# A change to a kernel

A Trainium2 kernel in Tile. Each change is traced through the code before it is run; then its result is given, and at the end why.

## The inputs

From the reference program:

~~~python
D_MODEL = 1024
BATCH = 1
SEQ = 512
DEPTH = 1
MIX_WIDTH = D_MODEL
CONV_CH = MIX_WIDTH // 2
RWKV_CH = MIX_WIDTH - CONV_CH
RWKV_HEAD = 64
RWKV_HEADS = RWKV_CH // RWKV_HEAD
CONV_WIDTH = 31
LORA_W = 64
LORA_A = 64
LORA_G = 128
RWKV_PROJ = 3 * RWKV_CH + LORA_W + LORA_A + LORA_G
IN_PROJ = 2 * CONV_CH + RWKV_PROJ
RWKV_SPLITS = [RWKV_CH, 2 * RWKV_CH, 3 * RWKV_CH, 3 * RWKV_CH + LORA_W, 3 * RWKV_CH + LORA_W + LORA_A]
PEER_HEADS = 8
PEER_NKEYS = 128
PEER_EXPERTS = PEER_NKEYS * PEER_NKEYS
PEER_DQ = 256
PEER_TOPK = 16
PEER_CHUNK = 128
RMS_EPS = 1e-6
LN_EPS = 1e-5
GN_EPS = 64e-5
F32 = jnp.float32
DEPTH_2 = 2
N_A = DEPTH_2 // 2
N_B = DEPTH_2 - N_A
DIFF_HEADS = 8
DIFF_HEAD_DIM = 64
DIFF_V_DIM = 2 * DIFF_HEAD_DIM
DIFF_QK_WIDTH = DIFF_HEADS * 2 * DIFF_HEAD_DIM
DIFF_V_WIDTH = DIFF_HEADS * DIFF_V_DIM
MLA_HEADS = 8
MLA_NOPE = 128
MLA_ROPE = 64
MLA_V = 128
Q_LORA = 384
KV_LORA = 256
D_FF = 4 * D_MODEL
ROPE_THETA = 10000.0
EPS = 1e-6
SUBLN_EPS = 1e-5
def setup_inputs(seed=0):
    out = dict(first_inputs(seed))
    for name, value in second_inputs(seed + 1).items():
        if name != "x":
            out[name + "_2"] = value
    return out
def setup_inputs(seed=0):
    import zlib
    import numpy as np
    out = dict(_drawn_inputs(seed))
    spreads = {}
    factors = {'norm_mix_g': 4.313,
     'conv_ln_w': 4.015,
     'conv_ln_b': 3.507,
     'rwkv_a0': 3.829,
     'rwkv_k_k': 2.708,
     'rwkv_k_a': 2.687,
     'rwkv_gn_w': 7.374,
     'rwkv_gn_b': 3.138,
     'norm_ffn_g': 8.0,
     'attn_norm_g_2': 3.04,
     'lambda_q2_2': 8.0,
     'lambda_k2_2': 6.97,
     'subln_g_2': 4.493,
     'kv_in_norm_g_2': 8.0,
     'kv_norm_g_2': 8.0,
     'q_norm_g_2': 8.0,
     'mlp_norm_g_2': 2.766,
     'final_norm_g_2': 8.018,
     'lambda_q1_2': 6.306,
     'lambda_k1_2': 3.106}
    for name, (base, spread) in spreads.items():
        noise = np.random.default_rng([zlib.crc32(name.encode()), seed]).standard_normal(out[name].shape)
        drawn = base * np.exp(spread * noise) if base else spread * noise
        out[name] = __import__('jax').numpy.asarray(drawn.astype(out[name].dtype))
    for name, factor in factors.items():
        out[name] = (out[name] * factor).astype(out[name].dtype)
    return out
~~~

## The kernel

This version passes the check below. Parts that the changes do not touch are left out, as marked.

~~~python
import math
from contextlib import ExitStack
import numpy as np
import concourse.bass as bass
import concourse.tile as tile
from concourse import mybir
F32 = mybir.dt.float32
F32R = mybir.dt.float32r
BF16 = mybir.dt.bfloat16
I32 = mybir.dt.int32
U32 = mybir.dt.uint32
AF = mybir.ActivationFunctionType
OP = mybir.AluOpType
AX = mybir.AxisListType
PSUM = bass.MemoryType.PSUM
P = 128
S = 512
D = 1024
NT = S // P
CH = 32
EPS = 1e-6
LN_EPS = 1e-5
GN_EPS = 64e-5
# ... lines 24 to 28 left out
def _tables():
    f32 = np.float32
    i = np.arange(P)
    s, t = i[:, None], i[None, :]
    ident = np.eye(P)
    u, w = (i % 32)[:, None], np.arange(32)[None, :]
    near = (u // 16) == (w // 16)
    strict = 1.0 * (u < w)
    incl = 1.0 * (u <= w)
    ndt = -1.0 * (near & (u < w))
    nd = -1.0 * (near & (w < u))
# ... lines 40 to 49 stand in the diff
    cos, sin = np.cos(ang), np.sin(ang)
# ... lines 51 to 58 stand in the diff
ROFF = {}
_o = 0
for _n, _l in ROWS:
    ROFF[_n] = _o
# ... lines 63 to 69 stand in the diff
    COFF[_n] = _o
    _o += _l
NCOLS = _o
def _kcols(w, nc):
    k, n = w.shape
    return w.reshape(k // P, P, n // nc, nc).transpose(2, 1, 0, 3).reshape(n // nc, P, (k // P) * nc)
def _krows(w, kb, nc=512):
    k, n = w.shape
    return w.reshape(k // P // kb, kb, P, n // nc, nc).transpose(3, 0, 2, 1, 4).reshape(-1, P, kb * nc)
def pack(i):
    i = {k: np.asarray(v) for k, v in i.items()}
    a = {}
    cst, rope = _tables()
    a['cst'], a['rope'] = cst, rope
    a['x'] = i['x'].reshape(NT, P, D)
    a['rows'] = np.concatenate([i[n].reshape(-1) for n, _ in ROWS])
    cols = []
    for n, l in COLS:
        v = i[n].reshape(-1)
        if n == 'conv_dw_w':
# ... lines 90 to 92 left out
    a['cols'] = np.concatenate(cols, 1)
# ... lines 94 to 117 left out
    return {k: np.ascontiguousarray(v) for k, v in a.items()}
class K:
    def __init__(self, tc, A, out):
        self.tc, self.nc, self.A, self.out = tc, tc.nc, A, out
    def mark(self, label):
        pass
    def col(self, name, j, n=1):
        o = COFF[name] + j
        return self.cols[:, o:o + n]
    def row_bc(self, tile_ap, name, off, n):
        r = self.A['rows']
        self.nc.sync.dma_start(tile_ap, bass.AP(tensor=r.tensor, offset=r.offset + ROFF[name] + off, ap=[[0, P], [1, n]]))
    def rsqrt(self, a, n, sm):
        nc = self.nc
        y = sm.tile([P, n], F32, name="rsq_y", tag=f"rsq_y{n}")
        i = sm.tile([P, n], I32, name="rsq_i", tag=f"rsq_i{n}")
        t = sm.tile([P, n], F32, name="rsq_t", tag=f"rsq_t{n}")
        nc.vector.tensor_scalar(i, a.bitcast(I32), 1, None, op0=OP.logical_shift_right)
# ... lines 136 to 144 stand in the diff
        ss = sm.tile([P, 1], F32, name="rms_ss", tag="rms_ss")
        nc.scalar.activation(scratch, x, AF.Square, accum_out=ss)
        nc.vector.tensor_scalar(ss, ss, 1.0 / n, eps, op0=OP.mult, op1=OP.add)
        return self.rsqrt(ss, 1, sm)
    def split(self, src, hi, lo):
        self.nc.scalar.activation(hi, src, AF.Copy)
        if lo is not None:
            self.nc.vector.tensor_tensor(lo, src, hi.bitcast(F32), op=OP.subtract)
# ... lines 153 to 162 left out
    def mmx(self, out, l, r, start, stop):
        mm = self.nc.tensor.matmul
        if l[1] is None:
# ... lines 166 to 172 left out
        return tuple(None if z is None else z[ix] for z in parts)
    def to_T(self, src, dst, nk, off, ps_pool=None, tag="B"):
        nc = self.nc
        for k0 in range(0, nk, 4):
            n = min(4, nk - k0)
            ps = (ps_pool or self.psB).tile([P, 4, P], F32, name="tps", tag=tag)
            for k in range(n):
                nc.tensor.transpose(ps[:, k, :], src[:, (k0 + k) * P:(k0 + k + 1) * P], self.ident)
            hi, lo = self.at(dst, slice(None), slice(k0, k0 + n), slice(off, off + P))
            self.split(ps[:, :n, :], hi, lo)
    def act_tile(self, pool, nk, N, tag, parts=True):
# ... lines 184 to 187 left out
    def rows_proj(self, tiles, act, nk, w, ns, nc_, kb, sink, w0=0):
        nkp = nk // kb
        A_ = slice(None)
        for n in ns:
            accs = [self.psA.tile([P, 512], F32, name="acc", tag="A") for _ in tiles]
            for kp in range(nkp):
                wt = self.wload(self.A[w][n * nkp + kp + w0], kb * nc_, act[1] is not None)
                for j in range(len(tiles)):
                    for k in range(kb):
                        kk = kp * kb + k
                        self.mmx(accs[j][:, :nc_], self.at(act, A_, kk, slice(j * P, (j + 1) * P)),
                                 self.at(wt, A_, slice(k * nc_, (k + 1) * nc_)), kk == 0, kk == nk - 1)
            for j, t in enumerate(tiles):
                sink(j, t, n, accs[j][:, :nc_])
    def cols_proj(self, N, act, nk, w, pieces, nc_, sink):
        per = nc_ // P
        A_ = slice(None)
        for pc in pieces:
            wt = self.wload(self.A[w][pc], nk * nc_, act[1] is not None)
            for i in range(per):
                ps = self.psA.tile([P, 512], F32, name="acc", tag="A")
                for k in range(nk):
                    sl = slice(k * nc_ + i * P, k * nc_ + (i + 1) * P)
                    self.mmx(ps[:, :N], self.at(wt, A_, sl), self.at(act, A_, k), k == 0, k == nk - 1)
                sink(pc * per + i, ps[:, :N])
    def setup(self, ctx):
        tc, nc, A = self.tc, self.nc, self.A
        cp = self.cpool = ctx.enter_context(tc.tile_pool(name="consts", bufs=1))
        self.psA = ctx.enter_context(tc.tile_pool(name="psA", bufs=3, space=PSUM))
        self.psB = ctx.enter_context(tc.tile_pool(name="psB", bufs=3, space=PSUM))
        self.psV = ctx.enter_context(tc.tile_pool(name="psV", bufs=1, space=PSUM))
# ... lines 219 to 232 stand in the diff
        nc = self.nc
        sc = pool.tile([P, 8, 32], F32, name="silu_c")
        sg = pool.tile([P, 8], F32, name="sig_c")
        nc.vector.memset(sc, 0.0)
        c = self.col('c', 0, 8)
        nc.scalar.activation(sg, c, AF.Sigmoid)
        nc.vector.tensor_tensor(sc[:, :, 0], sg, c, op=OP.mult)
        self.silu_c = sc
    def ada_round(self, pool, r, sinks):
        nc = self.nc
        ps = self.psA.tile([P, 512], F32, name="ada_ps", tag="A")
        rows = pool.tile([P, 512], F32, name="ada_rows", bufs=1)
        nc.gpsimd.memset(rows, 0.0)
        for j in range(4):
            nc.sync.dma_start(rows[32 * j:32 * j + 1], self.A['ada_b'][4 * r + j:4 * r + j + 1])
        for j in range(4):
            n = 4 * r + j
            for kp in range(4):
                w, _ = self.wload(self.A['ada_w'][4 * n + kp], 1024, False)
                for k in range(2):
                    kk = 2 * kp + k
# ... lines 254 to 259 stand in the diff
            sinks[j](b)
    def affine_sinks(self, a, b, g):
        nc = self.nc
        def sh(h):
            return lambda ps: nc.scalar.activation(b[:, h * 512:(h + 1) * 512], ps, AF.Copy)
        def sc(h):
            sl = slice(h * 512, (h + 1) * 512)
            return lambda ps: nc.vector.scalar_tensor_tensor(a[:, sl], ps, 1.0, g[:, sl], op0=OP.add, op1=OP.mult)
        return [sh(0), sh(1), sc(0), sc(1)]
    def copy_sinks(self, b):
        return [(lambda ps, h=h: self.nc.scalar.activation(b[:, h * 512:(h + 1) * 512], ps, AF.Copy)) for h in range(2)]
    def s1_setup(self, ctx):
        tc, nc, A = self.tc, self.nc, self.A
        pool = lambda n, b=1: ctx.enter_context(tc.tile_pool(name=n, bufs=b))
        self.wpool, self.nraw = pool("w1"), 4
        self.small = pool("small1", 2)
        bp = self.bpool = pool("bc")
# ... lines 277 to 279 left out
        self.gt_mix = bp.tile([P, D], F32, name="gt_mix")
# ... lines 281 to 286 left out
        self.X = bp.tile([P, 4, 64], F32, name="X")
        nc.gpsimd.memset(self.X, 0.0)
        self.carry = bp.tile([P, 14], F32, name="carry")
        nc.gpsimd.memset(self.carry, 0.0)
        self.tail = bp.tile([P, 4, TAPS - 1], F32, name="tail")
        nc.gpsimd.memset(self.tail, 0.0)
        self.omka = bp.tile([P, 4], F32, name="omka")
        nc.vector.tensor_scalar(self.omka, self.col('rwkv_k_a', 0, 4), -1.0, 1.0, op0=OP.mult, op1=OP.add)
        self.ommu = bp.tile([P, 14], F32, name="ommu")
        nc.vector.tensor_scalar(self.ommu, self.col('rwkv_mu', 0, 14), -1.0, 1.0, op0=OP.mult, op1=OP.add)
# ... lines 297 to 303 stand in the diff
    def s1_loads(self):
        nc, A = self.nc, self.A
        self.row_bc(self.a_ffn, 'norm_ffn_g', 0, D)
        self.row_bc(self.gnw, 'rwkv_gn_w', 0, 512)
        self.row_bc(self.gnb, 'rwkv_gn_b', 0, 512)
        nc.sync.dma_start(self.lora, A['lora'])
        nc.sync.dma_start(self.g2, A['g2'])
    def norm_mod(self, x, a, b, u, scr):
# ... lines 312 to 330 stand in the diff
        xs = gp.tile([P, 14, N], F32, name="xs")
        cv = gp.tile([P, 4, TAPS - 1 + N], F32, name="cv")
        nc.vector.tensor_copy(cv[:, :, :TAPS - 1], self.tail)
        gates = {}
        def sink(oc, ps):
            if oc >= 8:
                j = oc - 8
                pc = pool.tile([P, 1 + N], F32, name="pc", bufs=2)
                nc.vector.tensor_copy(pc[:, 0:1], self.carry[:, j:j + 1])
                nc.scalar.activation(pc[:, 1:], ps, AF.Copy)
                d = pool.tile([P, N], F32, name="dsh", bufs=2)
                nc.scalar.activation(d, ps, AF.Copy, scale=self.ommu[:, j:j + 1])
                nc.vector.tensor_copy(self.carry[:, j:j + 1], pc[:, N:])
                nc.vector.scalar_tensor_tensor(xs[:, j, :], pc[:, :N], self.col('rwkv_mu', j), d, op0=OP.mult, op1=OP.add)
                if j == 12:
                    nc.scalar.activation(xs[0:64, 12, :], xs[0:64, 12, :], AF.Tanh)
# ... lines 347 to 353 stand in the diff
        order = [20, 21] + list(range(8, 20)) + [4, 0, 5, 1, 6, 2, 7, 3]
        self.cols_proj(N, act, 8, 'w_in', order, P, sink)
        nc.vector.tensor_copy(self.tail, cv[:, :, N:])
        return xs, cv
    def s1_out(self, mix, tiles, act):
        nc, pool = self.nc, self.op
        xt = [pool.tile([P, D], F32, name="x1t", tag="x", bufs=2) for _ in tiles]
        for j, t in enumerate(tiles):
            nc.sync.dma_start(xt[j], self.A['x'][t])
        def sink(j, t, n, ps):
            sl = slice(n * 512, (n + 1) * 512)
            tmp = pool.tile([P, 512], F32, name="mo_t", bufs=1)
            nc.vector.tensor_tensor(tmp, ps, self.gt_mix[:, sl], op=OP.mult)
            nc.vector.tensor_tensor(xt[j][:, sl], xt[j][:, sl], tmp, op=OP.add)
        self.rows_proj(tiles, mix, 8, 'w_out', range(2), 512, 2, sink)
        for j, t in enumerate(tiles):
            nc.sync.dma_start(self.x1d[t], xt[j])
            u = pool.tile([P, D], F32, name="u2t", tag="u", bufs=1)
            self.norm_mod(xt[j], self.a_ffn, self.b_ffn, u, u)
            nc.sync.dma_start(self.u2d[t], u)
            self.to_T(u, act, 8, j * P, self.psA, "A")
    def rwkv(self, xs, mix, off):
        nc, pool, psB = self.nc, self.rp, self.psB
        r, k, v = xs[:, 0:4, :], xs[:, 4:8, :], xs[:, 8:12, :]
        TT, TS, STT, ACT, MM = nc.vector.tensor_tensor, nc.vector.tensor_scalar, nc.vector.scalar_tensor_tensor, nc.scalar.activation, nc.tensor.matmul
        HS = [slice(64 * h, 64 * h + 64) for h in range(2)]
        CS = [slice(32 * c, 32 * c + 32) for c in range(4)]
        PR = range(4)
        def arr(tag, *shape):
            return pool.tile([P] + list(shape or (4, P)), F32, name=tag, tag=tag)
        def bank(name, *shape):
# ... lines 385 to 391 stand in the diff
                MM(ps[:, p, :], self.lora[HS[half], p * P:(p + 1) * P], xs[HS[half], 12, :], start=True, stop=True)
            for p in PR:
# ... lines 394 to 407 stand in the diff
        w = arr("w", 4, 4, CH + 1)
        nc.gpsimd.memset(w[:, :, :, 0:1], 1.0)
        clc = cl.rearrange("p a (c s) -> p a c s", s=CH)
        for p in PR:
            ACT(w[:, p, :, 1:], clc[:, p], AF.Exp, scale=-DEC)
        winv = arr("W0")
        ACT(winv, cl, AF.Exp, scale=DEC)
        AR = arr("AR", 4, 2, P)
        for p in PR:
            TT(AR[:, p, 0].rearrange("q (c s) -> q c s", s=CH), kk[:, p].rearrange("q (c s) -> q c s", s=CH), w[:, p, :, :CH], op=OP.mult)
        t4 = arr("W3")
        for p in PR:
            ACT(t4[:, p, :], a[:, p, :], AF.Identity, scale=self.col('rwkv_k_a', p), bias=self.omka[:, p:p + 1])
        TT(kk, kk, a, op=OP.mult)
        beta = kk
        TT(beta, kk, winv, op=OP.mult)
        TT(k, k, t4, op=OP.mult)
        kap = winv
        TT(kap, k, winv, op=OP.mult)
        for p in PR:
            TT(AR[:, p, 1].rearrange("q (c s) -> q c s", s=CH), r[:, p].rearrange("q (c s) -> q c s", s=CH), w[:, p, :, 1:], op=OP.mult)
        rk = arr("W1")
        TT(rk, r, k, op=OP.mult)
        LM = arr("LM", 2, 4, 2, CH)
        S0 = arr("S0", 2, 4, CH)
        NF = arr("NF", 2, 4, 2, CH)
        BM = arr("BM", 2, 4, 96)
# ... lines 435 to 437 left out
        for h, hs in enumerate(HS):
# ... lines 439 to 443 left out
            pf = bank("pf", 4, CH)
# ... lines 445 to 457 left out
        for src, dst, sc in ((v, KV[:, 1], 1.0), (kap, KV[:, 0], 1.0), (AR, RHS[:, :, :, 0:64], -1.0), (beta, BM[:, :, :, 0:64], 1.0)):
# ... lines 459 to 519 left out
        XH = pool.tile([P, 4, 4, 64], F32, name="XH", tag="XH", bufs=1)
        i64 = bc4(cst(C_I64, 64), 64)
        X = self.X
        for c, cs in enumerate(CS):
            ps = bank("gps", 4, 96)
            for p in PR:
                for h, hs in enumerate(HS):
                    MM(ps[hs, p, :], TA[cs, h, p, 0:64], BM[cs, h, p], start=True, stop=True)
            TT(GT[:, c], ps[:, :, 0:64], i64, op=OP.add)
            TT(RT[:, c], ps[:, :, 64:], AR[:, :, 1, cs], op=OP.add)
            xp = bank("xp", 4, 64)
            for p in PR:
                for h, hs in enumerate(HS):
                    MM(xp[hs, p, :], KT[cs, p, hs], VT[cs, p, hs], start=p == 0, stop=False)
                    MM(xp[hs, p, :], BM[cs, h, p, 0:64], TA[cs, h, p, 64:], start=False, stop=False)
            for p in PR:
                for h, hs in enumerate(HS):
                    MM(xp[hs, p, :], GT[hs, c, p], X[hs, p], start=False, stop=p == 3)
            TT(XH[:, c], xp, w[:, :, c, CH:].to_broadcast([P, 4, 64]), op=OP.mult)
            X = XH[:, c]
        for h in range(2):
            ps = bank("yi", 4, 64)
            each(h, lambda p, cs: (
                MM(ps[cs, p, :], LM[cs, h, p, 1], VT[cs, p, HS[h]], start=True, stop=False),
                MM(ps[cs, p, :], BM[cs, h, p, 64:], TA[cs, h, p, 64:], start=False, stop=True)))
            ACT(yi[:, h], ps, AF.Copy)
        y = arr("W2", 4, 2, 64)
        for h, hs in enumerate(HS):
            ps = bank("yp", 4, 64)
            for c, cs in enumerate(CS):
                Xc = XH[:, c - 1] if c else self.X
                for p in PR:
                    MM(ps[cs, p, :], RT[hs, c, p], Xc[hs, p], start=True, stop=True)
# ... lines 553 to 571 stand in the diff
        for p in PR:
            MM(bp[:, 2 * p:2 * p + 2], rk[:, p, :], self.rkc[:, p, :], start=True, stop=True)
        bon = self.small.tile([P, 8], F32, name="bon")
        nc.vector.tensor_copy(bon, bp[:, :8])
        bv = arr("W0", 4, 2, 64)
        TT(bv, VT.rearrange("p a (h i) -> p a h i", i=64),
           bon.rearrange("p (a h) -> p a h", h=2)[:, :, :, None].to_broadcast([P, 4, 2, 64]), op=OP.mult)
        TT(y, y, bv.rearrange("p a h i -> p (a h i)"), op=OP.add)
        gp = bank("g_ps", 512)
        MM(gp, xs[:, 13, :], self.g2, start=True, stop=True)
        TT(y, y, gp, op=OP.mult)
        self.to_T(y, self.at(mix, slice(None), slice(4, 8)), 4, off)
    def conv(self, cv, mix, N):
        nc, pool = self.nc, self.ip
        TT, ACT, MM = nc.vector.tensor_tensor, nc.scalar.activation, nc.tensor.matmul
        acc = pool.tile([P, 4, N], F32, name="cacc")
        for j in range(4):
            o = COFF['conv_dw_w'] + TAPS * j
            nc.vector.tensor_scalar(acc[:, j, :], cv[:, j, 0:N], self.cols[:, o:o + 1], self.col('conv_dw_b', j),
                                    op0=OP.mult, op1=OP.add)
            for w in range(1, TAPS):
                nc.vector.scalar_tensor_tensor(acc[:, j, :], cv[:, j, w:w + N], self.cols[:, o + w:o + w + 1],
                                               acc[:, j, :], op0=OP.mult, op1=OP.add)
        mean = self.psB.tile([P, 512], F32, name="cmean", tag="B")
        for j in range(4):
            MM(mean[:, :N], self.ones, acc[:, j, :], start=j == 0, stop=j == 3)
# ... lines 598 to 600 left out
        sq = mix[0][:, 0:4, :]
        ACT(sq, acc, AF.Square)
        var = self.psB.tile([P, 512], F32, name="cvar", tag="B")
        for j in range(4):
            MM(var[:, :N], self.ones, sq[:, j, :], start=j == 0, stop=j == 3)
        rs = pool.tile([P, N], F32, name="crs", tag="cms")
        nc.vector.tensor_scalar(rs, var[:, :N], 1.0 / 512, LN_EPS, op0=OP.mult, op1=OP.add)
        ACT(rs, rs, AF.Sqrt)
        nc.vector.reciprocal(rs, rs)
        TT(acc, acc, rs[:, None, :].to_broadcast([P, 4, N]), op=OP.mult)
        for j in range(4):
            ACT(mix[0][:, j, :], acc[:, j, :], AF.Silu, scale=self.col('conv_ln_w', j), bias=self.col('conv_ln_b', j))
    def peer_setup(self, ctx):
        tc, nc = self.tc, self.nc
        self.gp = ctx.enter_context(tc.tile_pool(name="gather", bufs=1, side="right"))
        self.psmall = ctx.enter_context(tc.tile_pool(name="psmall", bufs=1, side="right"))
        self.gt_ffn = self.gp.tile([P, D], F32, name="gt_ffn")
# ... lines 618 to 623 left out
        vec.max_index(i[:, 8:16], v[:, 8:16], s)
    def route(self, act, tiles):
        nc, A, pool = self.nc, self.A, self.op
        TT, TS = nc.vector.tensor_tensor, nc.vector.tensor_scalar
        G = len(tiles)
        N = G * P
        v16 = [pool.tile([P, 8, 2, 16], F32, name="v16", tag=f"v16{j}") for j in range(G)]
# ... lines 631 to 641 stand in the diff
                nc.tensor.matmul(ps2[:, j, :], qT[:, j * P:(j + 1) * P], sk, start=True, stop=True)
            sc = pool.tile([P, G, P], F32, name="sc", bufs=2)
            nc.scalar.activation(sc, ps2[:, :G], AF.Copy)
            for j in range(G):
                self.top16(sc[:, j, :], v16[j][:, h, c, :], i16[j][:, h, c, :])
                if c == 0:
# ... lines 648 to 692 stand in the diff
        z = self.small.tile([P, 8], F32, name="gz")
        nc.vector.tensor_reduce(z, gate, op=OP.add, axis=AX.X)
# ... lines 695 to 701 stand in the diff
    def gather(self, table, idx_col):
        g = self.gp.tile([P, D], F32, name="gath", bufs=5)
        self.nc.gpsimd.indirect_dma_start(out=g, out_offset=None, in_=self.A[table],
                                          in_offset=bass.IndirectOffsetOnAxis(ap=idx_col, axis=0))
        return g
    def peer(self, t, gate, idx, idxT):
        nc = self.nc
# ... lines 709 to 715 stand in the diff
            nc.vector.scalar_tensor_tensor(scr, g, 1.0, u, op0=OP.mult, op1=OP.mult, accum_out=hc[:, s:s + 1])
        nc.scalar.activation(hc, hc, AF.Gelu)
        TT(hc, hc, gate, op=OP.mult)
        ps = self.psV.tile([P, 2, 512], F32, name="pv")
        nc.tensor.transpose(ps[:, 0, :P], hc, self.ident)
        aT = self.gp.tile([P, 4, 32], F32, name="aT", bufs=1)
        nc.scalar.activation(aT, ps[:, 0, :P].rearrange("p (q j) -> p q j", q=4), AF.Copy)
        for r in range(4):
            win = self.gp.tile([P, 4, 8, 32], F32, name="win", bufs=1)
# ... lines 725 to 735 left out
        x = self.gp.tile([P, D], F32, name="xo", tag="gath", bufs=5)
        nc.sync.dma_start(x, self.x1d[t])
        fg = self.gp.tile([P, D], F32, name="fing", tag="u2", bufs=1)
        for n in range(2):
            sl = slice(n * 512, (n + 1) * 512)
            tmp = self.gp.tile([P, 512], F32, name="po_t", tag="win", bufs=1)
            TT(tmp, ps[:, n, :], self.gt_ffn[:, sl], op=OP.mult)
            TT(x[:, sl], x[:, sl], tmp, op=OP.add)
        rstd = self.rms_rstd(x, D, EPS, fg, self.psmall)
        self.row_bc(fg, 'final_g', 0, D)
        nc.vector.scalar_tensor_tensor(x, x, rstd, fg, op0=OP.mult, op1=OP.mult)
        nc.sync.dma_start(self.x2d[t], x)
    def b2_setup(self, ctx):
        tc, nc = self.tc, self.nc
        self.wpool, self.nraw = ctx.enter_context(tc.tile_pool(name="w2", bufs=1)), 3
        self.small = ctx.enter_context(tc.tile_pool(name="small2", bufs=2))
        bp = self.b2c = ctx.enter_context(tc.tile_pool(name="b2c", bufs=1))
# ... lines 753 to 759 left out
        self.caus = bp.tile([P, P], BF16, name="caus")
# ... lines 761 to 771 left out
        self.sg = bp.tile([P, P], F32, name="sg")
# ... lines 773 to 792 left out
    def norm_T(self, pool, tiles, gname, goff, tag="act"):
        nc = self.nc
        N = len(tiles) * P
# ... lines 796 to 798 left out
        for j, t in enumerate(tiles):
            x = self.h[t]
            hn = pool.tile([P, D], F32, name="hn", bufs=2)
            rstd = self.rms_rstd(x, D, EPS, hn)
# ... lines 803 to 805 left out
    def rot(self, pool, ps, t, nh, out):
        nc = self.nc
        TT = nc.vector.tensor_tensor
# ... lines 809 to 816 left out
        TT(o, o, q, op=OP.add)
    def add_sink(self, j, t, n, ps):
        sl = slice(n * 512, (n + 1) * 512)
# ... lines 820 to 831 left out
        ps = self.psB.tile([P, 4, P], F32, name="aT_ps", tag="B")
# ... lines 833 to 838 left out
    def diff_attn(self, pool, tiles):
        nc = self.nc
        N = len(tiles) * P
        TT, TS, STT, ACT, MM = nc.vector.tensor_tensor, nc.vector.tensor_scalar, nc.vector.scalar_tensor_tensor, nc.scalar.activation, nc.tensor.matmul
# ... lines 843 to 845 left out
        def sink(j, t, n, ps):
# ... lines 847 to 854 left out
            dst, off = (qT, j * P) if n < 2 else (kT, t * P)
# ... lines 856 to 860 left out
        for j, t in enumerate(tiles):
            nk = (t + 1) * P
            o = pool.tile([P, 8, P], F32, name="o", tag="hn", bufs=2)
            pp = pool.tile([P, 2, 2, nk], F32, name="pp", tag="pq")
            for h in range(8):
                p = pp[:, h % 2]
                z = self.small.tile([P, 2], F32, name="z", bufs=4)
                for c in range(2):
                    cs = slice(64 * c, 64 * c + 64)
# ... lines 870 to 880 left out
            sq = pool.tile([P, 8, P], F32, name="o2", tag="hn", bufs=2)
# ... lines 882 to 885 left out
            rs = self.rsqrt(ss, 8, self.small)
# ... lines 887 to 890 left out
    def mlp(self, pool, tiles, l):
        nc = self.nc
        N = len(tiles) * P
        act = self.norm_T(pool, tiles, 'mlp_norm_g_2', l * D)
        for b in range(4):
            hT = self.act_tile(pool, 8, N, "big")
# ... lines 897 to 905 left out
    def rms_rows(self, pool, ps, n, g, out):
        scr = pool.tile([P, 512], F32, name="rr_s", tag="rot_t")
        rstd = self.rms_rstd(ps, n, EPS, scr[:, :n])
        self.nc.vector.scalar_tensor_tensor(out, ps, rstd, g, op0=OP.mult, op1=OP.mult)
    def mla(self, pool, tiles):
        nc = self.nc
        N = len(tiles) * P
        TS, ACT, MM = nc.vector.tensor_scalar, nc.scalar.activation, nc.tensor.matmul
        t0 = tiles[0] * P
        act = self.norm_T(pool, tiles, 'kv_in_norm_g_2', 0)
        cT = self.act_tile(pool, 2, N, "pq")
# ... lines 917 to 932 left out
        qcT = self.act_tile(pool, 3, N, "pq")
# ... lines 934 to 950 left out
        for j, t in enumerate(tiles):
# ... lines 952 to 954 left out
            pp = pool.tile([P, 2, nk], F32, name="pp", tag="pq")
            for h in range(8):
                hs = slice(64 * (h % 2), 64 * (h % 2) + 64)
# ... lines 958 to 970 left out
    def final2(self, pool, tiles):
# ... lines 972 to 974 left out
        for t in tiles:
            x = self.h[t]
            hn = pool.tile([P, D], F32, name="hn", bufs=2)
            rstd = self.rms_rstd(x, D, EPS, hn)
# ... lines 979 to 994 left out
def build(tc, A, out, groups=((0,), (1,), (2, 3)), groups2=((0, 1, 2), (3,))):
    with ExitStack() as ctx:
# ... lines 997 to 999 left out
        with ExitStack() as c1:
            k.s1_setup(c1)
            routed = {}
            fs = k.affine_sinks(k.a_ffn, k.b_ffn, k.a_ffn)
            def stage_mid(g, gp, xs, cv):
                N = len(g) * P
                mix = gp.tile([P, 8, N], F32, name="mix", tag="act"), None
                for j, t in enumerate(g):
                    k.mark(f'rwkv{t}')
                    k.rwkv(xs[:, :, j * P:(j + 1) * P], mix, j * P)
                    if j == 0:
                        k.mark(f'conv{g[0]}')
                        k.conv(cv, mix, N)
                return mix
            def stage_out(g, gp, mix):
                N = len(g) * P
                act = gp.tile([P, 8, N], F32, name="act2", tag="act"), None
                k.mark(f'out{g[0]}')
                k.s1_out(mix, g, act)
                k.mark(f'route{g[0]}')
                return k.route(act, g)
            def peer(t):
                k.mark(f'peer{t}')
                k.peer(t, *routed[t])
            def grp(g):
                s = ExitStack()
                gp = s.enter_context(tc.tile_pool(name=f"g{g[0]}", bufs=1))
                return s, gp, (gp.tile([P, 8, len(g) * P], F32, name="act", tag="act"), None)
            k.mark('ada')
            cada = ExitStack()
# ... lines 1030 to 1056 stand in the diff
            peer(0)
            mix1 = stage_mid(groups[1], g1, *x1)
            routed[1], = stage_out(groups[1], g1, mix1)
            peer(1)
            s1.close()
            s0.close()
            s2, g2, act2 = grp(groups[2])
            k.mark('in2')
            k.s1_act(act2, groups[2])
            x2 = k.s1_in(g2, act2, groups[2])
            mix2 = stage_mid(groups[2], g2, *x2)
            routed[2], routed[3] = stage_out(groups[2], g2, mix2)
            s2.close()
        for t in (2, 3):
            k.mark(f'peer{t}')
            k.peer(t, *routed[t])
        k.b2_setup(ctx)
        for tiles in groups2:
            with tc.tile_pool(name="b2", bufs=1) as pool:
# ... lines 1076 to 1089 left out
~~~

## The check

Each version is built for the chip and then run in the instruction-level simulator with its race detector on. The run must end, and the outputs must be finite and agree with the reference within bounds. A version can fail by a data race, a semaphore race, a deadlock, NaN or inf, wrong values, a read of memory that it has not written, or a refusal by the build. The simulator fills memory that was never written with NaN and refuses most reads of bytes that still belong to an earlier tile. Tile gives a tile its slot at its first write; tiles of one tag take their slots in the order in which the code first writes them, while other ready work may be reordered; a deadlock over slots is found when the kernel is built.

## Change 1, to the kernel above

~~~diff
--- before.py
+++ after.py
@@ -40,10 +40,11 @@
     f = 1.0 * (~near & (w < u))
     i32 = 1.0 * (u == w)
     i64 = 1.0 * ((i % 64)[:, None] == np.arange(64)[None, :])
-    blk = 1.0 * ((s // 64) == (t // 64))
+    hsum = 1.0 * ((i // 64)[:, None] == np.arange(32)[None, :])
+    hbc = np.concatenate([1.0 * (i[:, None] == 32 * p + (i // 64)[None, :]) for p in range(4)], 1)
     caus = np.where(t <= s, 0.0, NEG)
     io16 = np.broadcast_to(np.arange(16)[None, :], (P, 16)) * 1.0
-    cst = np.concatenate([ident, strict, incl, ndt, incl, nd, f, i32, i64, blk, caus, io16], 1).astype(f32)
+    cst = np.concatenate([ident, strict, incl, ndt, incl, nd, f, i32, i64, hsum, hbc, caus, io16], 1).astype(f32)
     pos = np.arange(S, dtype=f32)
     inv = f32(10000.0) ** (-np.arange(0, 64, 2, dtype=f32) / f32(64))
     ang = (pos[:, None] * inv[None, :]).astype(f32)
@@ -51,8 +52,8 @@
     rope = np.concatenate([cos, cos, -sin, sin], 1).astype(f32)
     rope = rope.reshape(NT, P, P).transpose(1, 0, 2).reshape(P, NT * P)
     return cst, np.ascontiguousarray(rope)
-C_ID, C_LM, C_ND, C_I32, C_I64, C_BLK, C_CAUS, C_IO, NCST = 0, 128, 256, 320, 352, 416, 544, 672, 688
-ROWS = [('norm_mix_g', 1024), ('norm_ffn_g', 1024), ('final_g', 1024), ('rwkv_gn_w', 512), ('rwkv_gn_b', 512),
+C_ID, C_LM, C_ND, C_I32, C_I64, C_HS, C_HB, C_CAUS, C_IO, NCST = 0, 128, 256, 320, 352, 416, 448, 960, 1088, 1104
+ROWS = [('norm_ffn_g', 1024), ('final_g', 1024), ('rwkv_gn_w', 512), ('rwkv_gn_b', 512),
         ('attn_norm_g_2', 2048), ('mlp_norm_g_2', 2048), ('kv_in_norm_g_2', 1024), ('final_norm_g_2', 1024),
         ('kv_norm_g_2', 256), ('q_norm_g_2', 384), ('subln_g_2', 128), ('lambda_q1_2', 64), ('lambda_k1_2', 64),
         ('lambda_q2_2', 64), ('lambda_k2_2', 64)]
@@ -63,7 +64,7 @@
     _o += _l
 NROWS = _o
 COLS = [('rwkv_mu', 14), ('rwkv_w0', 4), ('rwkv_a0', 4), ('rwkv_k_k', 4), ('rwkv_k_a', 4), ('rwkv_r_k', 4),
-        ('conv_dw_b', 4), ('conv_ln_w', 4), ('conv_ln_b', 4), ('c', 8), ('conv_dw_w', 124)]
+        ('conv_dw_b', 4), ('conv_ln_w', 4), ('conv_ln_b', 4), ('c', 8), ('norm_mix_g', 8), ('conv_dw_w', 124)]
 COFF = {}
 _o = 0
 for _n, _l in COLS:
@@ -136,9 +137,8 @@
         nc.vector.tensor_scalar(y.bitcast(I32), i, -1.0, float(0x5f3759df), op0=OP.mult, op1=OP.add)
         for _ in range(4):
             nc.vector.tensor_tensor(t, y, y, op=OP.mult)
-            nc.vector.tensor_tensor(t, t, a, op=OP.mult)
-            nc.vector.tensor_scalar(t, t, -0.5, 1.5, op0=OP.mult, op1=OP.add)
-            nc.vector.tensor_tensor(y, y, t, op=OP.mult)
+            nc.vector.scalar_tensor_tensor(t, t, -0.5, a, op0=OP.mult, op1=OP.mult)
+            nc.vector.scalar_tensor_tensor(y, t, 1.5, y, op0=OP.add, op1=OP.mult)
         return y
     def rms_rstd(self, x, n, eps, scratch, sm=None):
         nc, sm = self.nc, sm or self.small
@@ -219,14 +219,12 @@
         dp = self.dpool = ctx.enter_context(tc.tile_pool(name="scratch", bufs=1, space=bass.MemoryType.DRAM))
         self.x1d = [dp.tile([P, D], F32, name=f"x1d{t}") for t in range(NT)]
         self.u2d = [dp.tile([P, D], F32, name=f"u2d{t}") for t in range(NT)]
-        self.u1d = {t: dp.tile([P, D], F32, name=f"u1d{t}") for t in range(1, NT)}
         self.x2d = [dp.tile([P, D], F32, name=f"x2d{t}") for t in range(NT)]
         self.cols = cp.tile([P, NCOLS], F32, name="cols")
         nc.sync.dma_start(self.cols, A['cols'])
         self.cst = cp.tile([P, NCST], F32, name="cst")
         nc.sync.dma_start(self.cst, A['cst'])
         self.ident = self.cst[:, C_ID:C_ID + P]
-        self.blk = self.cst[:, C_BLK:C_BLK + P]
         self.ones = cp.tile([P, P], F32, name="ones")
         nc.vector.memset(self.ones, 1.0)
     def ada_setup(self, pool):
@@ -254,6 +252,8 @@
                     nc.tensor.matmul(ps[32 * j:32 * j + 32, :], self.silu_c[:, kk, :], w[:, k * 512:(k + 1) * 512],
                                      start=kk == 0, stop=kk == 7)
         nc.vector.tensor_tensor(rows, rows, ps, op=OP.add)
+        if sinks is None:
+            return rows
         for j in range(4):
             b = self.psA.tile([P, 512], F32, name="ada_bc", tag="A")
             nc.tensor.matmul(b, self.ones[32 * j:32 * j + 1, :], rows[32 * j:32 * j + 1, :], start=True, stop=True)
@@ -297,7 +297,7 @@
         self.rkc = bp.tile([P, 4, 2], F32, name="rkc")
         for h in range(2):
             nc.vector.tensor_tensor(self.rkc[:, :, h], self.col('rwkv_r_k', 0, 4),
-                                    self.blk[:, 64 * h:64 * h + 1].to_broadcast([P, 4]), op=OP.mult)
+                                    self.cst[:, C_HS + h:C_HS + h + 1].to_broadcast([P, 4]), op=OP.mult)
         self.msk = bp.tile([P, 512], F32, name="msk")
         nc.gpsimd.memset(self.msk, 1.0)
         nc.gpsimd.memset(self.msk.rearrange("p (c s) -> p c s", s=CH)[:, :, 0:1], 0.0)
@@ -312,19 +312,36 @@
         rstd = self.rms_rstd(x, D, EPS, scr)
         self.nc.vector.scalar_tensor_tensor(u, x, rstd, a, op0=OP.mult, op1=OP.mult)
         self.nc.vector.tensor_tensor(u, u, b, op=OP.add)
-    def s1_norm(self, t):
-        x = self.op.tile([P, D], F32, name="nx", tag="x", bufs=2)
-        self.nc.sync.dma_start(x, self.A['x'][t])
-        u = self.op.tile([P, D], F32, name="nu", tag="u", bufs=1)
-        self.norm_mod(x, self.a_mix, self.b_mix, u, u)
-        if t in self.u1d:
-            self.nc.sync.dma_start(self.u1d[t], u)
-        return u
+    def mix_cols(self, rows):
+        nc = self.nc
+        ps = self.psA.tile([P, 4, 4, 32], F32, name="mc_ps", tag="A")
+        for q in range(4):
+            nc.tensor.transpose(ps[:, q].rearrange("p a b -> p (a b)"), rows[:, q * P:(q + 1) * P], self.ident)
+        v = ps.rearrange("p q j s -> p j q s")
+        self.b_mix = self.bpool.tile([P, 2, 4], F32, name="b_mix")
+        self.a_mix = self.bpool.tile([P, 2, 4], F32, name="a_mix")
+        nc.vector.tensor_copy(self.b_mix, v[:, 0:2, :, 0])
+        nc.vector.scalar_tensor_tensor(self.a_mix, v[:, 2:4, :, 0], 1.0, self.col('norm_mix_g', 0, 8).rearrange("p (j q) -> p j q", j=2),
+                                       op0=OP.add, op1=OP.mult)
     def s1_act(self, act, tiles):
+        nc = self.nc
         for j, t in enumerate(tiles):
-            u = self.op.tile([P, D], F32, name="nl", tag="x", bufs=2)
-            self.nc.sync.dma_start(u, self.u1d[t])
-            self.to_T(u, act, 8, j * P, self.psA, "A")
+            x = self.op.tile([P, D], F32, name="nx", tag="x", bufs=2)
+            nc.sync.dma_start(x, self.A['x'][t])
+            u = self.op.tile([P, D], F32, name="nu", tag="u", bufs=1)
+            rstd = self.rms_rstd(x, D, EPS, u)
+            nc.vector.tensor_scalar(u, x, rstd, None, op0=OP.mult)
+            for k0 in range(2):
+                ps = self.psA.tile([P, 4, P], F32, name="tps", tag="A")
+                for k in range(4):
+                    nc.tensor.transpose(ps[:, k, :], u[:, (4 * k0 + k) * P:(4 * k0 + k + 1) * P], self.ident)
+                for k in range(4):
+                    a, b = self.a_mix[:, k0, k:k + 1], self.b_mix[:, k0, k:k + 1]
+                    dst = act[0][:, 4 * k0 + k, j * P:(j + 1) * P]
+                    if k0:
+                        nc.vector.tensor_scalar(dst, ps[:, k, :], a, b, op0=OP.mult, op1=OP.add)
+                    else:
+                        nc.scalar.activation(dst, ps[:, k, :], AF.Identity, scale=a, bias=b)
     def s1_in(self, gp, act, tiles):
         nc, pool = self.nc, self.ip
         N = len(tiles) * P
@@ -347,7 +364,7 @@
                 elif j == 13:
                     nc.scalar.activation(xs[:, 13, :], xs[:, 13, :], AF.Sigmoid)
             elif oc >= 4:
-                gates[oc - 4] = pool.tile([P, N], F32, name="sgb", bufs=2)
+                gates[oc - 4] = pool.tile([P, N], F32, name="sgb", bufs=1)
                 nc.scalar.activation(gates[oc - 4], ps, AF.Sigmoid)
             else:
                 nc.vector.tensor_tensor(cv[:, oc, TAPS - 1:], ps, gates[oc], op=OP.mult)
@@ -385,7 +402,7 @@
             return psB.tile([P] + list(shape or (4, P)), F32, name=name, tag="B")
         def cst(o, n):
             return self.cst[:, o:o + n]
-        sg, a, kk, rinv = arr("W0"), arr("W1"), arr("W2"), arr("W3")
+        sg, a, rinv = arr("W0"), arr("W1"), arr("W3")
         for half, dst, b in ((0, sg, 'rwkv_w0'), (1, a, 'rwkv_a0')):
             ps = bank("lo_ps")
             for p in PR:
@@ -394,14 +411,19 @@
                 ACT(dst[:, p, :], ps[:, p, :], AF.Sigmoid, bias=self.col(b, p))
         for p in PR:
             ACT(rinv[:, p, :], k[:, p, :], AF.Square, scale=self.col('rwkv_k_k', p))
-        ps = bank("kk_ps", 512)
-        MM(ps, self.blk, rinv.rearrange("p a n -> p (a n)"), start=True, stop=True)
-        rv = rinv.rearrange("p a n -> p (a n)")
-        TS(rv, ps, 1e-24, None, op0=OP.max)
-        ACT(rv, rv, AF.Sqrt)
-        nc.vector.reciprocal(rv, rv)
+        nrm = pool.tile([P, P], F32, name="nrm", tag="nrm")
+        ps = bank("kk_ps")
+        for p, cs in enumerate(CS):
+            MM(ps[cs, 0, :], cst(C_HS, 32), rinv[:, p, :], start=True, stop=True)
+        TS(nrm, ps[:, 0, :], 1e-24, None, op0=OP.max)
+        ACT(nrm, nrm, AF.Sqrt)
+        nc.vector.reciprocal(nrm, nrm)
+        rps = bank("rn_ps")
         for p in PR:
-            STT(kk[:, p, :], k[:, p, :], self.col('rwkv_k_k', p), rinv[:, p, :], op0=OP.mult, op1=OP.mult)
+            MM(rps[:, p, :], cst(C_HB + p * P, P), nrm, start=True, stop=True)
+        kk = arr("W2")
+        for p in PR:
+            STT(kk[:, p, :], k[:, p, :], self.col('rwkv_k_k', p), rps[:, p, :], op0=OP.mult, op1=OP.mult)
         cl = arr("W3")
         nc.vector.tensor_tensor_scan(cl.rearrange("p a n -> p (a n)"), self.msk, sg.rearrange("p a n -> p (a n)"), 0.0,
                                      op0=OP.mult, op1=OP.add)
@@ -553,19 +575,17 @@
             TT(y[:, :, h, :], ps, yi[:, h], op=OP.add)
         nc.gpsimd.tensor_copy(self.X, X)
         y3, y = y.rearrange("q p h i -> q (p h) i"), y.rearrange("q p h i -> q (p h i)")
-        def bc(z):
-            return z[:, :, None].to_broadcast([P, 8, 64])
-        m = self.small.tile([P, 8], F32, name="gn_m")
-        nc.vector.tensor_reduce(m, y3, op=OP.add, axis=AX.X)
-        TS(m, m, 1.0 / 64, None, op0=OP.mult)
-        TT(y3, y3, bc(m), op=OP.subtract)
-        sq = pool.tile([P, 512], F32, name="gn_sq", tag="W3")
-        ACT(sq, y, AF.Square)
+        st = self.small.tile([P, 8, 6], F32, name="gn_st")
+        mv = self.small.tile([P, 8, 2], F32, name="gn_mv")
+        for i in range(8):
+            nc.vector.bn_stats(st[:, i, :], y3[:, i, :])
+        for i in range(8):
+            nc.vector.bn_aggr(mv[:, i, :], st[:, i, :])
         vv = self.small.tile([P, 8], F32, name="gn_v")
-        nc.vector.tensor_reduce(vv, sq.rearrange("p (h i) -> p h i", i=64), op=OP.add, axis=AX.X)
-        TS(vv, vv, 1.0 / 64, GN_EPS, op0=OP.mult, op1=OP.add)
+        TS(vv, mv[:, :, 1], GN_EPS, None, op0=OP.add)
         rs = self.rsqrt(vv, 8, self.small)
-        TT(y3, y3, bc(rs), op=OP.mult)
+        for i in range(8):
+            TS(y3[:, i, :], y3[:, i, :], mv[:, i, 0:1], rs[:, i:i + 1], op0=OP.subtract, op1=OP.mult)
         TT(y, y, self.gnw, op=OP.mult)
         TT(y, y, self.gnb, op=OP.add)
         bp = bank("bon_ps", 512)
@@ -631,11 +651,13 @@
         i16 = [pool.tile([P, 8, 2, 16], U32, name="i16", tag=f"i16{j}") for j in range(G)]
         best = [pool.tile([P, 8, 16], F32, name="best", tag=f"best{j}") for j in range(G)]
         pos = [pool.tile([P, 8, 16], U32, name="pos", tag=f"pos{j}") for j in range(G)]
+        ids = [pool.tile([P, 2, P], F32, name="ids", tag=f"ids{j}") for j in range(G)]
+        idx = [self.gp.tile([P, P], I32, name=f"idx{t}") for t in tiles]
         def sink(hp, ps):
             h, c = hp // 2, hp % 2
             qT = pool.tile([P, N], F32, name="qTr", bufs=2)
             nc.scalar.activation(qT, ps, AF.Copy)
-            sk = pool.tile([P, P], F32, name="sk", bufs=3)
+            sk = pool.tile([P, P], F32, name="sk", bufs=2)
             nc.sync.dma_start(sk, A['skT'][:, hp * P:(hp + 1) * P])
             ps2 = self.psA.tile([P, 4, P], F32, name="s_ps", tag="A")
             for j in range(G):
@@ -648,45 +670,46 @@
                     continue
                 v0, v1 = v16[j][:, h, 0], v16[j][:, h, 1]
                 cand = pool.tile([P, 112], F32, name="cand", bufs=2)
-                for i0, i1, n in ((0, 4, 16), (4, 16, 4)):
-                    TT(cand[:, 16 * i0 if i0 == 0 else 64:64 if i0 == 0 else 112].rearrange("p (i j) -> p i j", j=n),
-                       v0[:, i0:i1, None].to_broadcast([P, i1 - i0, n]), v1[:, None, :n].to_broadcast([P, i1 - i0, n]), op=OP.add)
+                for o, i0, i1, n in ((0, 0, 4, 16), (64, 4, 16, 4)):
+                    m = i1 - i0
+                    TT(cand[:, o:o + m * n].rearrange("p (i j) -> p i j", j=n),
+                       v0[:, i0:i1, None].to_broadcast([P, m, n]), v1[:, None, :n].to_broadcast([P, m, n]), op=OP.add)
                 self.top16(cand, best[j][:, h, :], pos[j][:, h, :])
+                if h % 2:
+                    hs = slice(h - 1, h + 1)
+                    self.decode(pool, i16[j][:, hs], pos[j][:, hs], ids[j][:, :, 16 * (h - 1):16 * (h + 1)],
+                                idx[j][:, 16 * (h - 1):16 * (h + 1)])
         self.cols_proj(N, act, 8, 'w_q', range(16), P, sink)
-        return [self.decode(pool, t, v16[j], i16[j], best[j], pos[j]) for j, t in enumerate(tiles)]
-    def decode(self, pool, t, v16, i16, best, pos):
+        return [self.gates(pool, t, best[j], ids[j], idx[j]) for j, t in enumerate(tiles)]
+    def decode(self, pool, i16, pos, ids, idx):
         nc = self.nc
         TT, TS = nc.vector.tensor_tensor, nc.vector.tensor_scalar
-        i16f = pool.tile([P, 8, 2, 16], F32, name="i16f")
+        pp = pos.rearrange("p h k -> p (h k)")
+        i16f = pool.tile([P, 2, 2, 16], F32, name="i16f")
         nc.vector.tensor_copy(i16f, i16)
-        pf = pool.tile([P, 2, P], F32, name="pf")
-        pi = pool.tile([P, 4, P], U32, name="pi", tag="mo_t", bufs=1)
-        pp = pos.rearrange("p h k -> p (h k)")
-        big = pool.tile([P, P], F32, name="big")
+        big = pool.tile([P, 32], F32, name="big")
         TS(big, pp, 63.5, None, op0=OP.is_gt)
+        pi = pool.tile([P, 4, 32], U32, name="pi")
         for n, (sh, op) in enumerate(((4, OP.logical_shift_right), (15, OP.bitwise_and), (2, OP.logical_shift_right), (3, OP.bitwise_and))):
             TS(pi[:, n], pp, sh, None, op0=op)
-        pq = pool.tile([P, 4, P], F32, name="pq", tag="x", bufs=2)
+        pq = pool.tile([P, 4, 32], F32, name="pq")
         nc.vector.tensor_copy(pq, pi)
         TS(pq[:, 2], pq[:, 2], -12.0, None, op0=OP.add)
         TT(pq[:, 2:4], pq[:, 2:4], pq[:, 0:2], op=OP.subtract)
-        TT(pq[:, 2:4], pq[:, 2:4], big[:, None, :].to_broadcast([P, 2, P]), op=OP.mult)
-        TT(pf, pq[:, 0:2], pq[:, 2:4], op=OP.add)
-        ids = pool.tile([P, 2, P], F32, name="ids")
-        io = self.cst[:, C_IO:C_IO + 16]
-        B4 = [P, 4, 16, 16]
+        TT(pq[:, 2:4], pq[:, 2:4], big[:, None, :].to_broadcast([P, 2, 32]), op=OP.mult)
+        TT(pq[:, 0:2], pq[:, 0:2], pq[:, 2:4], op=OP.add)
+        oh = pool.tile([P, 2, 2, 16, 16], F32, name="oh", tag="u", bufs=1)
+        o3 = oh.rearrange("p c h s k -> p (c h s) k")
+        TT(o3, pq[:, 0:2].rearrange("p c n -> p (c n)")[:, :, None].to_broadcast([P, 64, 16]),
+           self.cst[:, None, C_IO:C_IO + 16].to_broadcast([P, 64, 16]), op=OP.is_equal)
         for c in range(2):
-            for hh in range(2):
-                sl = slice(64 * hh, 64 * hh + 64)
-                oh = pool.tile([P, 64, 16], F32, name="oh", tag="u", bufs=1)
-                TT(oh, pf[:, c, sl, None].to_broadcast([P, 64, 16]), io[:, None, :].to_broadcast([P, 64, 16]), op=OP.is_equal)
-                o4 = oh.rearrange("p (h s) k -> p h s k", h=4)
-                TT(o4, o4, i16f[:, 4 * hh:4 * hh + 4, c, None, :].to_broadcast(B4), op=OP.mult)
-                nc.vector.tensor_reduce(ids[:, c, sl], oh, op=OP.add, axis=AX.X)
-        idf = pool.tile([P, P], F32, name="idf")
-        nc.vector.scalar_tensor_tensor(idf, ids[:, 0, :], float(P), ids[:, 1, :], op0=OP.mult, op1=OP.add)
-        idx = self.gp.tile([P, P], I32, name=f"idx{t}")
-        nc.vector.tensor_copy(idx, idf)
+            TT(oh[:, c], oh[:, c], i16f[:, :, c, None, :].to_broadcast([P, 2, 16, 16]), op=OP.mult)
+        nc.vector.tensor_reduce(ids, oh.rearrange("p c h s k -> p c (h s) k"), op=OP.add, axis=AX.X)
+        nc.vector.scalar_tensor_tensor(ids[:, 0], ids[:, 0], float(P), ids[:, 1], op0=OP.mult, op1=OP.add)
+        nc.vector.tensor_copy(idx, ids[:, 0])
+    def gates(self, pool, t, best, ids, idx):
+        nc = self.nc
+        TT = nc.vector.tensor_tensor
         gate = self.gp.tile([P, 8, 16], F32, name=f"gate{t}")
         TT(gate, best, best[:, :, 0:1].to_broadcast([P, 8, 16]), op=OP.subtract)
         nc.scalar.activation(gate, gate, AF.Exp)
@@ -695,7 +718,7 @@
         nc.vector.reciprocal(z, z)
         TT(gate, gate, z[:, :, None].to_broadcast([P, 8, 16]), op=OP.mult)
         ps = self.psA.tile([P, 4, P], F32, name="idt_ps", tag="A")
-        nc.tensor.transpose(ps[:, 0, :], idf, self.ident)
+        nc.tensor.transpose(ps[:, 0, :], ids[:, 0, :], self.ident)
         idxT = self.gp.tile([P, P], I32, name=f"idxT{t}")
         nc.vector.tensor_copy(idxT, ps[:, 0, :])
         return gate.rearrange("p h k -> p (h k)"), idx, idxT
@@ -709,7 +732,7 @@
         TT = nc.vector.tensor_tensor
         u = self.gp.tile([P, D], F32, name="u2", bufs=1)
         nc.sync.dma_start(u, self.u2d[t])
-        hc = self.gp.tile([P, P], F32, name="hc", bufs=2)
+        hc = self.gp.tile([P, P], F32, name="hc", bufs=1)
         scr = self.gp.tile([P, D], BF16, name="dots")
         for s in range(P):
             g = self.gather('peer_u', idx[:, s:s + 1])
@@ -1030,27 +1053,18 @@
             ap = cada.enter_context(tc.tile_pool(name="ada", bufs=1, side="right"))
             k.ada_setup(ap)
             s0, g0, act0 = grp(groups[0])
-            with tc.tile_pool(name="mixg", bufs=1) as mp:
-                k.a_mix = mp.tile([P, D], F32, name="a_mix")
-                k.b_mix = mp.tile([P, D], F32, name="b_mix")
-                k.row_bc(k.a_mix, 'norm_mix_g', 0, D)
-                k.ada_round(ap, 0, k.affine_sinks(k.a_mix, k.b_mix, k.a_mix))
-                k.mark('norm0')
-                k.to_T(k.s1_norm(0), act0, 8, 0, k.psA, "A")
-                k.mark('in0')
-                x0 = k.s1_in(g0, act0, groups[0])
-                k.mark('norm')
-                for t in range(1, NT):
-                    k.s1_norm(t)
+            k.mix_cols(k.ada_round(ap, 0, None))
+            k.mark('in0')
+            k.s1_act(act0, groups[0])
+            x0 = k.s1_in(g0, act0, groups[0])
             s1, g1, act1 = grp(groups[1])
             k.s1_loads()
             mix0 = stage_mid(groups[0], g0, *x0)
-            k.mark('ada')
-            k.ada_round(ap, 1, k.copy_sinks(k.gt_mix) + fs[:2])
             k.mark('in1')
             k.s1_act(act1, groups[1])
             x1 = k.s1_in(g1, act1, groups[1])
             k.mark('ada')
+            k.ada_round(ap, 1, k.copy_sinks(k.gt_mix) + fs[:2])
             k.ada_round(ap, 2, fs[2:] + k.copy_sinks(k.gt_ffn))
             cada.close()
             routed[0], = stage_out(groups[0], g0, mix0)
~~~

### Trace

**Step 1. The hunks in order.**
1. `_tables`: `blk` (128 columns) gives way to `hsum` (32) and `hbc` (512); the offsets move.
2. `norm_mix_g` moves from `ROWS` to `COLS` (8 columns).
3. `rsqrt`: the Newton step is fused into two `scalar_tensor_tensor`.
4. `setup`: `u1d` and `self.blk` go.
5. `ada_round` returns `rows` when `sinks is None`.
6. `rkc` reads `C_HS + h`.
7. `mix_cols` is new (psA tag "A", `a_mix`, `b_mix` as `[P,2,4]`); `s1_act` normalises, transposes and applies the affine itself.
8. `sgb`, `sk` and `hc` lose one buffer each.
9. `rwkv`: the head norm goes through `nrm`, `kk_ps`, `rn_ps`; group norm uses `bn_stats`/`bn_aggr`.
10. `route`/`decode`/`gates`: decoding runs per head pair; tags `ids{j}`, `idx{t}`, `oh` on "u".
11. `build`: pool `mixg` goes; `ada_round(ap, 1, …)` moves after `s1_in` of group 1.

**Step 2. Constants.** Widths: ident 128; strict, incl, ndt, incl 128 (to 256); nd, f 64 (to 320); i32 to 352; i64 to 416; hsum to 448; hbc to 960; caus to 1088; io16 to 1104. These match `C_HS=416, C_HB=448, C_CAUS=960, C_IO=1088, NCST=1104`. `hsum[i,h]` is 1 where `i//64 == h`, equal to old `blk[:, 64h]`, so `rkc` is unchanged.

**Step 3. Packing.** Lines 90 to 92 of `pack` are left out. The layout used for `c` is visible in use: `silu_c[:, kk, :]` contracts against weight row block `kk`, so column k, partition p holds element 128k+p. The printed loop treats only `conv_dw_w` apart, so `norm_mix_g` gets that layout too.

**Step 4. `rsqrt`.** t = y²; t = (t·−0.5)·a; y = (t+1.5)·y. This is y(1.5 − 0.5·a·y²), the old formula.

**Step 5. `mix_cols`.** `rows` is memset, rows 32j get the bias, and `rows += ps` covers all 128 partitions, since four groups of matmuls of 32 columns fill `ps`. Transpose q gives `ps[p, q, 32j+s] = rows[32j+s, 128q+p]`. At s=0, `v[p,j,q]` is element 512j+128q+p. The old sinks were `sh(0), sh(1), sc(0), sc(1)`, so j=0,1 is shift and j=2,3 is scale, as the new slices take them. `b_mix[:, k0, k]` is feature 128(4k0+k)+p; the gain rearranged `(j q)` with j=2 has column 4j+q. The tile is 512 fp32, one bank. Each vector op has one PSUM input. `rows` (`bufs=1`) has its last readers in these transposes, before round 1 rewrites it.

**Step 6. `s1_act`.** `u` is written as Square scratch, then as `x·rstd`. For k0=0 chunks 0 to 3 go through ScalarE `scale=a, bias=b`; for k0=1 chunks 4 to 7 go through VectorE with two fp32 pointer scalars. Result: x·rstd·(1+scale)·g + shift per feature partition, all 8 chunks at `j*P`. Is a bank read by two engines? Each `k0` has its own `ps`, read by one engine. `act[1]` is None, so only `act[0]` is needed.

**Step 7. Tags "x" and "u".** With group (2,3): `nx` t=2, t=3 take both "x" slots and free them after the `tensor_scalar`; `nu` rotates one slot, released by eight transposes that need only psA slots, drained by ops that do not wait on "u". In `route`, `oh` now takes "u" inside the `w_q` loop. The prior owner `u2t` is released by its DMA and `to_T`, all written earlier in `s1_out`. `oh` is 2·2·16·16·4 = 4096 bytes, the size of `u`.

**Step 8. Fewer buffers.** Order `4, 0, 5, 1, 6, 2, 7, 3`: gate 0 is written, read by oc=0, then gate 1 is written. One `sgb` slot is enough. `sk` is loaded and consumed inside one sink. `hc` of `peer(t)` is read last by its transpose, which does not depend on `peer(t+1)`. No slot cycle forms.

**Step 9. Head norm.** `MM(ps[cs,0,:], hsum, rinv[:,p,:])`: K=128, M=32, output partitions 32p to 32p+31, so all 128 partitions of `ps[:,0,:]` are written. The four groups sit in different quadrants; the Trainium skill (PSUM) states that such groups in one bank are independent and that column tiles may share a bank. Row 32p+h holds the sum for head h; other rows are 0, become 1e-24, then 1e-12, then 1e12, finite. `hbc_p[i,m]` is 1 at i = 32p+m//64, so `rps[m,p,n] = nrm[32p+m//64, n]`, and 0·1e12 adds 0. The four `rn_ps` matmuls are single, `start=True`; clearing bits leaves earlier columns' data in place. `rinv` (W3) is released after `kk_ps`, before `cl` takes W3. `kk` is first written where it was before.

**Step 10. Group norm.** `y3[:, i, :]` is 64 elements; `st[:, i, :]` has 6 values, `mv[:, i, :]` 2. The code reads `mv[...,0]` as mean and `mv[...,1]` as variance. The Trainium skill does not say what `bn_aggr` writes; a population variance matches the old `1/64` formula. Every `st` and `mv` slice is written for i=0 to 7 before use. `vv` is contiguous for the `bitcast` in `rsqrt`.

**Step 11. Decode.** Candidates: offset 0, 4×16 = 64 entries; offset 64, 12×4 = 48, to 112. Position 37: (2,5). Position 64: 16−12 = 4, 0. Position 111: 27−12 = 15, 3. The blend `pq[0:2] += big·(pq[2:4]−pq[0:2])` equals the old `pf`. The call is at c=1, h = 1,3,5,7, when `i16` and `pos` of heads h−1 and h are written; slices 0:32 to 96:128 cover `ids` and `idx`. `oh[c,h,s,k]` is multiplied by `i16f[:, h, c, k]`, reduced over k to `[P,2,32]`, matching the strided `ids` view. `ids[:,0] = 128·ids0 + ids1` reaches at most 16383, exact. `oh[:, c]` has three free dims, as old `o4`. `gates` transposes `ids[:,0,:]`, a contiguous 128-column slice fully written by h=7.

**Step 12. Moved `ada_round` 1.** It writes `gt_mix` and `b_ffn`; their readers are in `s1_out`, reached through `stage_out` after `cada.close()`. `fs[2:]` still follows `s1_loads`. `gt_ffn` is untouched by the move.

**Step 13. Space.** `cst` grows 416·4 = 1664 bytes, `nrm` 512, `cols` 32, `gn_st`/`gn_mv` 512. `sgb` saves up to 1 KiB, `sk` and `hc` 512 each, and the decode tiles shrink (`i16f`, `pf`, `big`, `idf` lose about 2.6 KiB against 1 KiB each for `pi`+`pq` and a second `ids`). `mixg` (8 KiB) goes. The total cannot be formed from the printed pools; the net change is small.

**Step 14. Weighing.** No printed line yields a race, slot cycle, unwritten read or index error. The riskiest new access is the read of `ps[:, 0, :]` into `nrm` and its broadcast through `hbc`; it is closed by the loop over `CS`, which writes all four quadrants, and by `OP.max` with 1e-24, which keeps unused rows finite. Residual risk lies in the `bn_aggr` output and SBUF space. The version is expected to pass.

Verdict before the run: it passes the check (chance of passing: 77 in 100).

### Result

The version passed the check.

## Why change 1 passed

A near version failed with a data race:

~~~text
PsumBankConflict: PSUM bank conflict (core 0): PE WRITE(rn_ps_672) and the earlier PE WRITE(rn_ps_672) both use PSUM bank 3, partitions 0-31, and nothing orders them: the earlier instruction is PE instruction #233 and engine PE is only synchronized with PE instructions through #232. PSUM collision: two Tensor Engine matmuls from different row tiles (stationary operands at SBUF partitions 0 and 32, tiling mode 32x128) write the same PSUM bank quadrant (partitions 0-127 and 0-127) without ordering. The PE array runs different row tiles of one tiling mode concurrently; on trn2 this is NRT error 1004 (PSUM_COLLISION) at 4 or more fp32 columns per matmul and silently wrong sums at 1-2 columns.
[cut]
~~~

From that version to this one (the hunks that bear on the fault; 3 others are left out):

~~~diff
--- before.py
+++ after.py
@@ -42,5 +42,5 @@
     i64 = 1.0 * ((i % 64)[:, None] == np.arange(64)[None, :])
     hsum = 1.0 * ((i // 64)[:, None] == np.arange(32)[None, :])
-    hbc = 1.0 * ((i % 32)[:, None] == (i // 64)[None, :])
+    hbc = np.concatenate([1.0 * (i[:, None] == 32 * p + (i // 64)[None, :]) for p in range(4)], 1)
     caus = np.where(t <= s, 0.0, NEG)
     io16 = np.broadcast_to(np.arange(16)[None, :], (P, 16)) * 1.0
@@ -53,5 +53,5 @@
     rope = rope.reshape(NT, P, P).transpose(1, 0, 2).reshape(P, NT * P)
     return cst, np.ascontiguousarray(rope)
-C_ID, C_LM, C_ND, C_I32, C_I64, C_HS, C_HB, C_CAUS, C_IO, NCST = 0, 128, 256, 320, 352, 416, 448, 576, 704, 720
+C_ID, C_LM, C_ND, C_I32, C_I64, C_HS, C_HB, C_CAUS, C_IO, NCST = 0, 128, 256, 320, 352, 416, 448, 960, 1088, 1104
 ROWS = [('norm_ffn_g', 1024), ('final_g', 1024), ('rwkv_gn_w', 512), ('rwkv_gn_b', 512),
         ('attn_norm_g_2', 2048), ('mlp_norm_g_2', 2048), ('kv_in_norm_g_2', 1024), ('final_norm_g_2', 1024),
@@ -420,6 +420,6 @@
         nc.vector.reciprocal(nrm, nrm)
         rps = bank("rn_ps")
-        for p, cs in enumerate(CS):
-            MM(rps[:, p, :], self.cst[cs, C_HB:C_HB + P], nrm[cs, :], start=True, stop=True)
+        for p in PR:
+            MM(rps[:, p, :], cst(C_HB + p * P, P), nrm, start=True, stop=True)
         kk = arr("W2")
         for p in PR:
~~~

The most fragile place is the broadcast into `rn_ps`: four matmuls write one tile of 4 × 128 fp32, 2048 bytes per partition, one bank, each on partitions 0-127.

The near version used `self.cst[cs, C_HB:C_HB + P]` and `nrm[cs, :]`, operands of 32 partitions starting at 0, 32, 64 and 96, so four row tiles. The message names `rn_ps_672`, bank 3, tiling mode 32x128 and stationary operands at partitions 0 and 32, likely p=0 and p=1. The rule stands in the message and in the Trainium skill (PSUM), which agree: different row tiles of one tiling mode cannot write one bank quadrant at the same time, and software must order them. With 128 columns per matmul both give error 1004 on the chip (not run).

The four writes to one bank remain in the passing version. They are protected by `MM(rps[:, p, :], cst(C_HB + p * P, P), nrm, start=True, stop=True)`: both operands span all 128 partitions from 0, so no row tiles differ. The choice of rows moves into `hbc`, widened from 128 to 512 columns (`NCST` 720 to 1104), with a 1 at row 32p + m//64. All 128 rows of `nrm` now enter each contraction, where the near version took 32, and for each output row all but one are multiplied by 0; `OP.max` with 1e-24 holds the unused rows at a finite 1e12, as it did in the near version. The pass is a simulator result only.

The trace in hindsight. Step 9 decided it, but incompletely. It checked `kk_ps` for K=128 and column tiles, and the finite unused rows, yet closed `rn_ps` on "clearing bits leaves earlier columns' data in place" without asking about row tiles. Step 14 named the broadcast through `hbc` as the riskiest access and closed it by the `CS` loop and `OP.max`; the full-partition operands that prevent the bank conflict went unnamed.

Step 3 rested on left-out lines of `pack`, step 10 on a guess at the output of `bn_aggr`, step 13 on pools not printed. The result settles all three for the build and the simulator: the values agree within bounds and the space fits.

To carry over. When a change adds several matmuls into one PSUM tile, check the start partition and height of their SBUF operands: in one tiling mode, stationary slices at different 32-partition offsets are different row tiles and must not write the same bank quadrant unordered.
